# A change to a kernel

A Trainium2 kernel in Tile. Each change is traced through the code before it is run; then its result is given, and at the end why.

## The inputs

From the reference program:

~~~python
D_MODEL = 1024
BATCH = 1
SEQ = 512
DEPTH = 2
GRID_W = 64
CTX_LEN = 256
EPS = 1e-6
NEG = -1e30
Q_BLOCK = 128
ROPE_DIM = 64
ROPE_THETA = 10000.0
A_HEADS = 8
A_KV_HEADS = 2
A_HEAD_DIM = ROPE_DIM
A_WINDOW = 128
B_HEADS = 4
B_HEAD_DIM = ROPE_DIM
C_HEADS = 4
C_Q_RANK = 256
C_KV_RANK = 128
C_NOPE_DIM = 128
C_ROPE_DIM = ROPE_DIM
C_V_DIM = 128
D_HEADS = 8
D_HEAD_DIM = 64
D_WIN_ROWS = 8
D_WIN_COLS = 16
MIX_EVEN = A_HEADS * A_HEAD_DIM + B_HEADS * 2 * B_HEAD_DIM
MIX_ODD = C_HEADS * C_V_DIM + D_HEADS * D_HEAD_DIM
EVEN_SPLITS = (A_HEADS * A_HEAD_DIM, A_KV_HEADS * A_HEAD_DIM, A_KV_HEADS * A_HEAD_DIM, B_HEADS * 2 * B_HEAD_DIM, B_HEADS * 2 * B_HEAD_DIM, B_HEADS * 2 * B_HEAD_DIM, MIX_EVEN)
ODD_SPLITS = (C_Q_RANK, C_KV_RANK, C_ROPE_DIM, D_HEADS * D_HEAD_DIM, D_HEADS * D_HEAD_DIM, D_HEADS * D_HEAD_DIM, MIX_ODD)
IN_EVEN = sum(EVEN_SPLITS)
IN_ODD = sum(ODD_SPLITS)
HEAD_DIM = 64
LRU_WIDTH = 512
LRU_BLOCKS = 8
LRU_BLOCK = LRU_WIDTH // LRU_BLOCKS
def setup_inputs(seed=0):
    out = dict(first_inputs(seed))
    for name, value in second_inputs(seed + 1).items():
        if name != "x":
            out[name + "_2"] = value
    return out
def setup_inputs(seed=0):
    import zlib
    import numpy as np
    out = dict(_drawn_inputs(seed))
    spreads = {}
    factors = {'ev_norm_g': 6.452,
     'ev_b_ada': 2.707,
     'ev_a_sink': 8.0,
     'ev_b_lambda': 8.0,
     'ev_b_subln_g': 7.434,
     'od_norm_g': 8.0,
     'od_b_ada': 4.064,
     'od_c_q_norm_g': 8.0,
     'od_c_kv_norm_g': 8.0,
     'od_d_rpb': 8.0,
     'l0_norm_mix_2': 3.319,
     'l0_norm_ffn_2': 4.245,
     'l0_mod_b_2': 3.597,
     'l0_conv_b_2': 8.0,
     'l0_lru_ba_2': 8.0,
     'l0_lru_bx_2': 8.0,
     'l0_cmp_pe_k_2': 8.0,
     'l0_cmp_w1_k_2': 4.308,
     'l0_cmp_w2_k_2': 4.307,
     'l1_norm_mix_2': 5.349,
     'l1_norm_ffn_2': 4.345,
     'l1_mod_b_2': 5.687}
    for name, (base, spread) in spreads.items():
        noise = np.random.default_rng([zlib.crc32(name.encode()), seed]).standard_normal(out[name].shape)
        drawn = base * np.exp(spread * noise) if base else spread * noise
        out[name] = jnp.asarray(drawn.astype(out[name].dtype))
    for name, factor in factors.items():
        out[name] = (out[name] * factor).astype(out[name].dtype)
    return out
~~~

## The kernel

This version passes the check below. Parts that the changes do not touch are left out, as marked.

~~~python
import math
from contextlib import ExitStack
import numpy as np
import concourse.bass as bass
import concourse.tile as tile
from concourse import mybir
from concourse._compat import with_exitstack
F32 = mybir.dt.float32
F32R = mybir.dt.float32r
I32 = mybir.dt.int32
AF = mybir.ActivationFunctionType
ALU = mybir.AluOpType
AX = mybir.AxisListType
PSUM = bass.MemoryType.PSUM
P = 128
D = 1024
KT = D // P
S = 512
L = 256
NB = S // P
NEG = -1e30
# ... lines 22 to 38 left out
class Net:
    def __init__(self, ctx, tc, d, out):
        self.ctx, self.tc, self.nc, self.d, self.out = ctx, tc, tc.nc, d, out
        self.flip = 0
        self.fq, self.due, self.pend = [], 0.0, None
        self.pw = 772
        pool = lambda name, bufs, **kw: ctx.enter_context(tc.tile_pool(name=name, bufs=bufs, reuse_waits="tile", **kw))
# ... lines 46 to 51 left out
        self.psS = pool("psS", 2, space=PSUM)
        self.psT = pool("psT", 2, space=PSUM)
        self.psM = pool("psM", 2, space=PSUM)
    def mark(self, name, tiles):
        pass
    def slot(self):
        return self.xp.tile([P, S], F32, tag="x", name="x")
    def S(self):
        return self.psS.tile([P, 1024], F32, tag="S", name="psS")
    def raw(self):
        return self.wp.tile([P, 1024], F32, tag="raw", name="raw", bufs=4)
    def T(self):
        return self.psT.tile([P, 512], F32, tag="T", name="psT")
    def M(self):
        return self.psM.tile([P, 512], F32, tag="M", name="psM")
# ... lines 67 to 71 left out
    def copy(self, out, in_):
        self.flip ^= 1
        if self.flip:
            self.nc.scalar.activation(out, in_, AF.Copy)
        else:
            self.nc.vector.tensor_copy(out, in_)
# ... lines 78 to 86 left out
        raw = self.raw()
# ... lines 88 to 92 left out
    def mm3(self, out, lhs, rhs, start, stop):
        mm = self.nc.tensor.matmul
        (lh, ll), (rh, rl) = lhs, rhs
        mm(out, lhsT=lh, rhs=rh, start=start, stop=False)
        mm(out, lhsT=lh, rhs=rl, start=False, stop=False)
        mm(out, lhsT=ll, rhs=rh, start=False, stop=stop)
    def proj(self, outs, w, hs, m=P, nk=KT, k0=0, total=KT):
        H, Lo = w
        for k in range(nk):
            lhs = (H[:, k * m:(k + 1) * m], Lo[:, k * m:(k + 1) * m])
            for o, h in zip(outs, hs):
# ... lines 104 to 118 left out
    def bcast_rows(self, out, y, n):
        for b in range(n):
            self.nc.tensor.matmul(out[:, b * P:(b + 1) * P], lhsT=y[:, b:b + 1].to_broadcast([P, P]), rhs=self.ident,
                                  start=True, stop=True)
    def sumsq(self, acc, k, x, c0):
# ... lines 124 to 128 left out
        else:
            sq = self.slot()[:, :n]
            nc.scalar.activation(sq, x, AF.Square)
            nc.vector.tensor_add(a, a, sq)
    def colsum(self, acc):
        nb = acc.shape[-1] // P
        ss = self.T()[:, :nb]
# ... lines 136 to 147 left out
    def scaled(self, xs, bc, s, sh, out, c0, perm=False):
# ... lines 149 to 151 left out
        for k in range(KT):
            t = self.slot()[:, :n]
# ... lines 154 to 167 left out
    def out_proj(self, wload, parts, last, update, done, total=KT):
# ... lines 169 to 176 left out
        whole, split = parts
        for m in range(KT - last):
            chunk(m, whole)
        for p in split:
            for m in range(KT - last, KT):
                chunk(m, [p])
            done(p[0])
    def silu_cols(self, name, cols):
        nc = self.nc
        st = self.cp.tile([P, KT, 32], F32, tag=name, name=name)
        nc.gpsimd.memset(st, 0.0)
        for i, c in enumerate(cols):
            th = self.sp.tile([P, 8], F32, tag="th", name="th")
            nc.scalar.activation(th, self.vec(c), AF.Tanh, scale=0.5)
            nc.vector.scalar_tensor_tensor(th, th, 1.0, self.vec(c), op0=ALU.add, op1=ALU.mult)
            nc.vector.tensor_scalar(st[:, :, i], th, 0.5, None, op0=ALU.mult)
        return st
    def gemv(self, pre, chunks):
        nc = self.nc
        first = pre in ("ev", "od")
        W = self.d[pre + ("_w_ada" if first else "_mod_w")]
        st, ncond, dst = (self.st1, 2, self.mods[pre]) if first else (self.st2, 1, self.mods[pre])
        bias = self.vec(pre + ("_b_ada" if first else "_b"))
        def item(m):
            raw = self.raw()
            nc.sync.dma_start(out=raw, in_=W[m])
            ps = self.M()[:, :P]
            for k in range(KT):
                j = k % 4
                nc.tensor.matmul(ps[32 * j:32 * j + 32, :], lhsT=st[:, k, :], rhs=raw[:, k * P:(k + 1) * P],
                                 start=(k < 4), stop=(k >= 4))
            self.gtail()
            i = m % 4
            if not i:
                self.gsb = self.gp.tile([P, 4 * P], F32, tag="gsb", name="gsb")
            self.copy(self.gsb[:, i * P:(i + 1) * P], ps)
            if i == 3:
                self.gpend = lambda sb=self.gsb: tail(m - 3, sb)
        def tail(m, sb):
            tr = self.T()
            for i in range(4):
                nc.tensor.transpose(tr[:, i * P:(i + 1) * P], sb[:, i * P:(i + 1) * P], self.ident)
            v = tr.rearrange("p (c j r) -> p c r j", c=4, j=4)[:, :, 0:ncond, :]
            o = dst[:, m:m + 4, :]
            nc.vector.tensor_reduce(out=o, in_=v, op=ALU.add, axis=AX.X)
            nc.vector.tensor_add(o, o, bias[:, m:m + 4].unsqueeze(2).to_broadcast([P, 4, ncond]))
        return [(0.55, lambda m=m: item(m)) for m in chunks]
    def gtail(self):
        if self.gpend is not None:
            self.gpend()
            self.gpend = None
    def queue(self, *work):
        self.fq += work
    def load(self):
        return sum(c for c, _ in self.fq)
    def fill(self, budget):
        self.due += budget
        while self.fq and self.due > 0:
            self.pop()
    def pop(self):
        c, f = self.fq.pop(0)
        f()
        self.due -= c
# ... lines 240 to 245 stand in the diff
        self.gtail()
        self.due = 0.0
    def step(self, second):
        if self.pend is not None:
            self.pend()
        self.pend = second
    @staticmethod
    def mix(a, b):
        out, n = [], 0
        for i, x in enumerate(a):
            out.append(x)
            m = (i + 1) * len(b) // len(a)
            out += b[n:m]
            n = m
        return out + b[n:]
    def scale_cols(self, name, g, mod, c0, cond):
        s = self.cp.tile([P, KT], F32, tag=name, name=name)
        self.nc.vector.scalar_tensor_tensor(s, mod[:, c0:c0 + KT, cond], 1.0, g, op0=ALU.add, op1=ALU.mult)
        return s
    def rope(self, t, ps, c0, perm):
        nc = self.nc
        m, n = t.shape
        r = self.slot()[:m, :n]
        nc.vector.stream_shuffle(r, ps, mask=ROT)
        if perm:
            v = lambda a: a.rearrange("p (c r) -> p c r", r=8)
            w = lambda a: a.rearrange("p (r c) -> p c r", r=8)[:, c0 // 8:(c0 + n) // 8]
        else:
            v, w = lambda a: a, lambda a: a[:, c0:c0 + n]
        nc.vector.tensor_mul(v(t), v(ps), w(self.cos[:m]))
        nc.gpsimd.tensor_mul(v(r), v(r), w(self.sin[:m]))
        nc.vector.tensor_add(t, t, r)
    def stack(self, st, t, c0, scale):
        n = t.shape[-1]
        for i in range(2):
            a, b = slice(64 * i, 64 * i + 64), slice(64 - 64 * i, 128 - 64 * i)
            h, l = st[i][a, c0:c0 + n], st[i][b, c0:c0 + n]
            self.split(t[a], h, l, scale)
    def stacks(self, pool, n):
        return [pool.tile([P, n], F32R, tag="qst", name="qst") for _ in range(2)]
    def dups(self, pool, n, heads=2):
        return [[pool.tile([P, n], F32R, tag="kdup", name="kdup") for _ in range(2)] for _ in range(heads)]
    def dup(self, kd, t, c0):
        n = t.shape[-1]
        for i, (h, l) in enumerate(kd):
            a = slice(64 * i, 64 * i + 64)
            self.split(t[a], h[a, c0:c0 + n], l[a, c0:c0 + n])
    def spread(self, kd):
        for i, hl in enumerate(kd):
            a, b = slice(64 * i, 64 * i + 64), slice(64 - 64 * i, 128 - 64 * i)
            for t in hl:
                self.nc.gpsimd.dma_start(out=t[b], in_=t[a])
    def scores(self, out, q, k, c0, c1):
        mm = self.nc.tensor.matmul
        mm(out, lhsT=q, rhs=k[0][:, c0:c1], start=True, stop=False)
        mm(out, lhsT=q, rhs=k[1][:, c0:c1], start=False, stop=True)
    def soft_masked(self, ps, mask, w, l, init, sink=None):
        nc = self.nc
        p = self.ap.tile([P, self.pw], F32, tag="P", name="P")
        m = self.sp.tile([P, 1], F32, tag="m", name="m", bufs=8)
        e = w
        if sink is not None:
# ... lines 308 to 313 left out
    def soft(self, ps, w, l):
        nc = self.nc
        p = self.ap.tile([P, self.pw], F32, tag="P", name="P")
        m = self.sp.tile([P, 1], F32, tag="m", name="m", bufs=8)
# ... lines 318 to 320 left out
    def pv(self, items):
        nc = self.nc
        for g in range(0, len(items), 4):
            grp = items[g:g + 4]
            n = len(grp) * P
            tr = self.T()
            for i, it in enumerate(grp):
                nc.tensor.transpose(tr[:, i * P:(i + 1) * P], it[0], self.ident)
            pt = self.slot()
            self.copy(pt[:, :n], tr[:, :n])
            for i, it in enumerate(grp):
                nc.tensor.matmul(it[2], lhsT=it[1], rhs=pt[:, i * P:(i + 1) * P], start=it[3], stop=it[4])
# ... lines 333 to 336 left out
    def cut(hs, c0, n):
        return [(h[:, c0:c0 + n], l[:, c0:c0 + n]) for h, l in hs]
    def parts(self, wap, groups, sink, m=P):
        st = {}
        def part(i):
            if not i:
                st["w"] = self.loadw(wap)
            h, c0 = groups[i]
            ps = self.M()[:m, :h[0][0].shape[-1]]
            self.proj([ps], st["w"], [h], m=m)
            sink(c0, ps)
        return [(0.01015 * h[0][0].shape[-1], lambda i=i: part(i)) for i, (h, _) in enumerate(groups)]
    def tok_v(self, outs, wname, hs, res):
        st = {}
        def part(half, tb):
# ... lines 352 to 354 left out
            h, c0 = hs[tb]
# ... lines 356 to 363 left out
            self.copy(outs[tb][:, half * 256:half * 256 + 256], ps)
# ... lines 365 to 367 left out
    def setup(self):
# ... lines 369 to 371 left out
        self.ident = cp.tile([P, P], F32, tag="ident", name="ident")
        nc.sync.dma_start(out=self.ident, in_=d["ident"])
# ... lines 374 to 381 left out
    def even(self):
        nc, d, tc = self.nc, self.d, self.tc
        self.x_es = self.ctx.enter_context(ExitStack())
        with ExitStack() as es:
            pool = lambda name, bufs: es.enter_context(tc.tile_pool(name=name, bufs=bufs, reuse_waits="tile"))
# ... lines 387 to 389 left out
            self.xp = self.y_es.enter_context(tc.tile_pool(name="tmp", bufs=6, reuse_waits="tile"))
            self.yp = self.y_es.enter_context(tc.tile_pool(name="y32", bufs=8, reuse_waits="tile"))
# ... lines 392 to 397 left out
            acc, cacc = self.slot(), self.slot()
# ... lines 399 to 425 left out
            self.xp = self.x_es.enter_context(tc.tile_pool(name="x", bufs=13, side="right", reuse_waits="tile"))
            self.cx_es = ExitStack()
            cxp = self.cx_es.enter_context(tc.tile_pool(name="cx", bufs=8, reuse_waits="tile"))
            acc, cacc = self.slot(), cxp.tile([P, L], F32, tag="cacc", name="cacc", bufs=1)
# ... lines 430 to 436 left out
            def update(m, key, ps):
                if key == "x":
                    x = self.x[m] = self.slot()
# ... lines 440 to 459 left out
    def even_attn(self, hx, hc, mod):
# ... lines 461 to 463 left out
        hs = [(hx, 0), (hc, S)]
        hs_tok = [(hx, tb * P) for tb in range(NB)] + [(hc, tb * P) for tb in range(L // P)]
        with ExitStack() as es:
            pool = lambda name, bufs, e=es: e.enter_context(tc.tile_pool(name=name, bufs=bufs, reuse_waits="tile"))
            self.ap = pool("attn", 5)
            tpool = pool("evt", 2)
# ... lines 470 to 476 left out
            def roped(c0, ps):
                if c0 >= S:
                    return ps
                t = tpool.tile([P, S], F32, tag="t", name="t")
                self.rope(t, ps, c0, False)
                return t
            def q_parts(key, wap):
                def sink(c0, ps):
                    if not c0:
                        R[key, "st"] = self.stacks(qp, S + L)
                    self.stack(R[key, "st"], roped(c0, ps), c0, 0.125)
                return self.parts(wap, hs, sink)
            def k_parts(key, wap, kp):
# ... lines 490 to 495 left out
                return self.parts(wap, hs, sink)
            def g_parts(key, wap):
# ... lines 498 to 503 left out
                return self.parts(wap, hs, sink)
# ... lines 505 to 514 left out
            def v_sink(c0, ps):
                n = ps.shape[-1]
                t = tpool.tile([P, S], F32, tag="t", name="t")[:, :n]
                nc.scalar.activation(t, ps, AF.Copy)
                tr = self.T()
                for c in range(n // P):
                    nc.tensor.transpose(tr[:, c * P:(c + 1) * P], t[:, c * P:(c + 1) * P], self.ident)
                self.copy(va[:, c0 // P:(c0 + n) // P, :], tr[:, :n])
            self.queue(*k_parts("A", wi[0], kpA), *self.parts(wi[1], hs, v_sink))
            for j in range(2):
                self.queue(*q_parts(("A", j), wi[2 + 2 * j]), *g_parts(("A", j), wi[3 + 2 * j]))
            self.need(R, ("A", 0))
            def a_first(j, n):
                if n < NB:
                    lo, hi = max(0, n - 1) * P, min(NB, n + 2) * P
# ... lines 530 to 535 left out
                for i in range(2):
# ... lines 537 to 542 left out
                    if n >= NB:
# ... lines 544 to 567 left out
            for j in range(4):
                self.need(R, ("A", j))
                if 0 < j < 3:
                    self.queue(*q_parts(("A", j + 1), wi[4 + 2 * j]), *g_parts(("A", j + 1), wi[5 + 2 * j]))
                if j == 3:
                    self.queue(*q_parts(("B", 0), wi[10]), *g_parts(("B", 0), wi[12]))
# ... lines 574 to 576 left out
                for n in range(NB + 2):
# ... lines 578 to 584 left out
            def b_parts(h):
                return (q_parts(("B", h), wi[10 + 3 * h]) + k_parts(("B", h), wi[11 + 3 * h], kpB)
# ... lines 587 to 602 left out
            def b_first(h, n):
                kn = 6 if n < NB else 2
# ... lines 605 to 608 left out
                for i in range(2):
                    q = R[("B", h), "st"][i][:, n * P:(n + 1) * P]
                    sc = self.S()
                    if n < NB:
# ... lines 613 to 618 left out
            def b_second(h, n, y, sq, kn, w, ls, pr):
# ... lines 620 to 631 left out
                if n == NB + 1:
                    bc = self.rstd_rows(sq, 1.0 / P)
                    nc.vector.tensor_mul(y, y, bc)
            for h in range(4):
# ... lines 636 to 640 left out
                for n in range(NB + 2):
# ... lines 642 to 649 left out
    def soft_sink(self, ps, w, l, nsink):
        nc = self.nc
        p = self.ap.tile([P, self.pw], F32, tag="P", name="P")
        m = self.sp.tile([P, 1], F32, tag="m", name="m", bufs=8)
        e = self.sp.tile([P, 1], F32, tag="e", name="e", bufs=8)
# ... lines 655 to 660 left out
    def odd(self):
        nc, d, tc, c1 = self.nc, self.d, self.tc, self.c1
        with ExitStack() as es:
            pool = lambda name, bufs, e=es: e.enter_context(tc.tile_pool(name=name, bufs=bufs, reuse_waits="tile"))
# ... lines 665 to 670 left out
            tpool = pool("odt", 2, esM)
# ... lines 672 to 675 left out
            hs = [(hx, 0), (hc, S)]
# ... lines 677 to 679 left out
            def g_parts(j, wap):
# ... lines 681 to 684 left out
                return self.parts(wap, hs[:1], sink)
            mp = pool("mla", 1, esM)
            mp2 = pool("mla2", 2, esM)
            def small_norm(srcs, gains, n, dim, tag):
                acc = self.ap.tile([P, self.pw], F32, tag="P", name="P")[:, :n]
                nc.scalar.activation(acc, srcs[0], AF.Square)
                for t in srcs[1:]:
                    sq = self.slot()
# ... lines 693 to 703 left out
            ckv = self.ap.tile([P, self.pw], F32, tag="P", name="P")[:, :S + L]
# ... lines 705 to 708 left out
            def cq_sink(i):
                def sink(_, ps):
                    R["cq", i] = self.slot()
# ... lines 712 to 716 left out
            def kr_sink(c0, ps):
                if not c0:
                    t = tpool.tile([P, S], F32, tag="t", name="t")[:64]
# ... lines 720 to 725 left out
            def vm_part(tb):
# ... lines 727 to 732 left out
                self.copy(vm[tb], ps)
            qscale = 192.0 ** -0.5
            def qp_part(h):
# ... lines 736 to 739 left out
                t = tpool.tile([P, S], F32, tag="t", name="t")
# ... lines 741 to 761 left out
            pk, pr = self.parts(wi[0], hs[:1], ckv_sink), self.parts(d["od_w_kr"], hs[:1], kr_sink, m=64)
            self.queue(*pk, *pr, *self.parts(wi[1], hs[:1], cq_sink(0)), *self.parts(wi[2], hs[:1], cq_sink(1)),
                       *self.parts(wi[0], hs[1:], ckv_sink), *self.parts(d["od_w_kr"], hs[1:], kr_sink, m=64))
            self.queue(*[(0.65, lambda tb=tb: vm_part(tb)) for tb in range(6)], *m_parts(0))
            self.need(R, 0)
            def m_first(h, n):
# ... lines 768 to 771 left out
                mm = nc.tensor.matmul
                for c0, c1_ in ((0, S), (S, S + L)):
                    o = sc[:, c0:c1_]
                    mm(o, lhsT=qh[:, sl], rhs=knh[:, c0:c1_], start=True, stop=False)
                    mm(o, lhsT=qh[:, sl], rhs=knl[:, c0:c1_], start=False, stop=False)
                    mm(o, lhsT=ql[:, sl], rhs=knh[:, c0:c1_], start=False, stop=False)
                    mm(o, lhsT=qpe[:, sl], rhs=krd[0][0][:, c0:c1_], start=False, stop=False)
                    mm(o, lhsT=qpe[:, sl], rhs=krd[0][1][:, c0:c1_], start=False, stop=True)
# ... lines 780 to 789 left out
            for h in range(4):
# ... lines 791 to 793 left out
                for n in range(NB):
# ... lines 795 to 810 left out
            def q_parts(j, wap):
                def sink(_, ps):
                    R["q", j] = self.stacks(qp, S)
                    self.stack(R["q", j], ps, 0, 0.125)
                return self.parts(wap, hs[:1], sink)
            def k_parts(j, wap):
# ... lines 817 to 822 left out
                return self.parts(wap, hs, sink)
# ... lines 824 to 834 left out
            def d_parts(j):
                return ([(0.0, lambda: bias_part(j))] + q_parts(j, wi[7 + 3 * j]) + k_parts(j, wi[8 + 3 * j])
                        + g_parts(4 + j, wi[9 + 3 * j]))
            def d_first(j, n):
                lo, hi = max(0, n - 1) * P, min(NB, n + 2) * P
# ... lines 840 to 871 left out
            self.queue(*self.tok_v(vd, "od_w_vd", [(hx, tb * P) for tb in range(NB)] + [(hc, tb * P) for tb in range(L // P)],
                                   R), *d_parts(0))
            for j in range(4):
# ... lines 875 to 877 left out
                for n in range(NB):
# ... lines 879 to 889 left out
            self.cp = self.x_es.enter_context(tc.tile_pool(name="const2", bufs=1, side="right", reuse_waits="tile"))
# ... lines 891 to 900 left out
            def update(m, key, ps):
# ... lines 902 to 907 left out
                sq = self.slot()[:, :n]
# ... lines 909 to 937 left out
    def ffn(self, pre, h, gate, done):
        nc, d, tc = self.nc, self.d, self.tc
        NF = 22
        with ExitStack() as es:
            fp = es.enter_context(tc.tile_pool(name=pre + "ffn", bufs=1, reuse_waits="tile"))
            pieces = [[fp.tile([P, S], F32R, tag=f"p{i}", name=f"p{i}", bufs=NF) for i in range(2)] for _ in range(NF)]
            def hidden(f, c0, n):
                hs = [self.cut(h, c0, n)]
                pg = self.M()[:, :n]
                self.proj([pg], self.loadw(d[pre + "_wg"][f]), hs)
                sg = self.slot()[:, :n]
                nc.scalar.activation(sg, pg, AF.Silu)
                pu = self.S()[:, :n]
                self.proj([pu], self.loadw(d[pre + "_wu"][f]), hs)
# ... lines 952 to 970 left out
    def norm_to(self, s, sh):
        hs = []
        def done(acc, c0, n):
            if not c0:
                hs.extend(self.htiles(S))
            self.norm_part(self.x, acc, c0, n, s, sh, hs)
        return hs, done
# ... lines 978 to 983 left out
    def layer0(self):
# ... lines 985 to 990 left out
        with ExitStack() as es:
            pool = lambda name, bufs: es.enter_context(tc.tile_pool(name=name, bufs=bufs, reuse_waits="tile"))
# ... lines 993 to 995 left out
            tpool = pool("t0", 2)
# ... lines 997 to 1000 left out
            hs = [(h, 0)]
# ... lines 1002 to 1006 left out
            cmk = cp.tile([P, NB, 31], F32, tag="cmk", name="cmk")
            nc.sync.dma_start(out=cmk, in_=d["mask_cmp"])
# ... lines 1009 to 1026 left out
                w1 = [self.raw() for _ in range(2)]
                pz = self.M()[:, :62].rearrange("p (g i) -> p g i", g=2)
                for u in range(2):
                    nc.sync.dma_start(out=w1[u], in_=d["w1_" + nm][u])
                    t = R["c" + nm][u].rearrange("p (g c) -> p g c", g=2)
                    for j in range(8):
                        nc.tensor.matmul(pz, lhsT=w1[u][:, j * P:(j + 1) * P],
                                         rhs=t[:, :, 8 * u + j:8 * u + j + 8 * 30 + 1:8],
                                         start=(u + j == 0), stop=(u + j == 8))
                z = cp.tile([P, 62], F32, tag="z" + nm, name="z" + nm)
                nc.scalar.activation(z.rearrange("p (g i) -> p g i", g=2), pz, AF.Copy)
                R["g" + nm] = cp.tile([P, 62], F32, tag="gz" + nm, name="gz" + nm)
                self.gelu2(R["g" + nm], z, 62)
            def cmp_out(nm):
                gz = R["g" + nm]
                if nm == "k":
                    ps = self.M()[:, :62]
                    nc.tensor.matmul(ps, lhsT=w2k, rhs=gz, start=True, stop=True)
                    kc = cp.tile([P, 2, 32], F32, tag="kc", name="kc")
                    nc.gpsimd.memset(kc[:, :, 31:32], 0.0)
                    nc.vector.tensor_copy(kc[:, :, 0:31], ps.rearrange("p (g i) -> p g i", g=2))
                    R["kc"] = [cp.tile([P, 2, 32], F32R, tag=f"kc{i}", name=f"kc{i}") for i in range(2)]
                    self.split(kc, R["kc"][0], R["kc"][1], 0.5)
                else:
                    ps = self.M()[:31, :128]
                    for g in range(2):
                        nc.tensor.matmul(ps[:, 64 * g:64 * g + 64], lhsT=gz[:, 31 * g:31 * g + 31], rhs=w2v,
                                         start=True, stop=True)
                    R["vc"] = cp.tile([31, 2, 64], F32, tag="vcm", name="vcm")
                    nc.vector.tensor_scalar(R["vc"], ps.rearrange("p (g e) -> p g e", g=2), 0.5, None, op0=ALU.mult)
            def k_sink(nm):
                def sink(c0, ps):
                    if not c0:
                        R["k" + nm] = self.dups(kp, S)
                    self.dup(R["k" + nm], ps, c0)
                    if c0 + ps.shape[-1] == S:
                        self.spread(R["k" + nm])
                return sink
            def v_sink(nm):
                def sink(_, ps):
                    R["v" + nm] = self.tok_major(cp, tpool, ps, "v" + nm)
                return sink
            def gate_sink(_, ps):
                tg = tpool.tile([P, S], F32, tag="t", name="t")[:24]
                nc.scalar.activation(tg, ps, AF.Tanh, scale=0.5)
                tr = self.T()
                for n in range(NB):
                    nc.tensor.transpose(tr[:, n * 24:n * 24 + 24], tg[:, n * P:(n + 1) * P], self.ident[:24, :24])
                R["gt"] = cp.tile([P, NB, 8, 3], F32, tag="gts", name="gts")
                nc.vector.tensor_scalar(R["gt"].rearrange("p n h c -> p (n h c)"), tr[:, :96], 1.0, 0.5,
                                        op0=ALU.add, op1=ALU.mult)
            def q_parts(j):
                def sink(_, ps):
                    R["q", j] = self.stacks(qp, S)
                    self.stack(R["q", j], ps, 0, 0.125)
                return self.parts(wi[6 + j], hs, sink)
            gv = self.gemv("l1", range(48))
            lru = self.lru_parts(hs, wi, pool, ys)
            for c0 in (0, 256):
                hh = [(self.cut(h, c0, 256), c0)]
                self.queue(*self.parts(wi[2], hh, k_sink("s")), *self.parts(wi[3], hh, k_sink("w")),
                           *self.parts(wi[0], hh, cmp_sink("k")), *self.parts(wi[1], hh, cmp_sink("v")))
# ... lines 1089 to 1102 stand in the diff
            self.drain()
            self.mark("l0_y", [a for a, _ in ys])
            hf, done = self.norm_to(sf, shf)
            self.res_out(lambda m: [(self.loadw(d["l0_w_out"][m]), KT)], ys, gm, 4, done)
        self.mark("l0_mix", self.x)
        self.l1mods = self.second_mods("l1")
        self.h, done = self.norm_to(*self.l1mods[:2])
        self.ffn("l0", hf, gf, done)
        self.mark("l0", self.x)
    def tok_major(self, pool, tpool, ps, tag):
        nc = self.nc
        t = tpool.tile([P, S], F32, tag="t", name="t")
        nc.scalar.activation(t, ps, AF.Copy)
        tr = self.T()
        for c in range(NB):
            nc.tensor.transpose(tr[:, c * P:(c + 1) * P], t[:, c * P:(c + 1) * P], self.ident)
        v = pool.tile([P, NB, P], F32, tag=tag, name=tag)
        nc.vector.tensor_copy(v.rearrange("p c e -> p (c e)"), tr)
        return v
    def gelu2(self, out, z, n):
        nc = self.nc
        t = self.slot()[:, :n]
        nc.scalar.activation(t, z, AF.Square)
        nc.vector.tensor_scalar(t, t, GELU_C * 0.044715, GELU_C, op0=ALU.mult, op1=ALU.add)
        nc.vector.tensor_mul(t, t, z)
        nc.scalar.activation(t, t, AF.Tanh)
        nc.vector.scalar_tensor_tensor(out, t, 1.0, z, op0=ALU.add, op1=ALU.mult)
    def lru_parts(self, hs, wi, pool, ys):
        nc, d = self.nc, self.d
        lp = pool("lru", 1)
        lam = self.vec("lam")
        s = [self.sp.tile([P, 4], F32, tag=f"sp{i}", name=f"sp{i}") for i in range(2)]
        nc.scalar.activation(s[0], lam, AF.Abs)
        nc.scalar.activation(s[0], s[0], AF.Exp, scale=-1.0)
        nc.scalar.activation(s[0], s[0], AF.Ln, bias=self.ones, scale=1.0)
        nc.vector.tensor_scalar(s[1], lam, -1.0, 0.0, op0=ALU.mult, op1=ALU.max)
        sp4, nsp4 = (lp.tile([P, 4], F32, tag=f"sp4{i}", name=f"sp4{i}") for i in range(2))
        nc.vector.tensor_add(s[1], s[1], s[0])
        nc.vector.tensor_scalar(sp4, s[1], 4.0, None, op0=ALU.mult)
        nc.vector.tensor_scalar(nsp4, s[1], -4.0, None, op0=ALU.mult)
        hb = lp.tile([P, 8], F32, tag="hb", name="hb")
        nc.vector.tensor_scalar(hb[:, 0:4], self.vec("ba"), 0.5, None, op0=ALU.mult)
        nc.vector.tensor_scalar(hb[:, 4:8], self.vec("bx"), 0.5, None, op0=ALU.mult)
        cw = self.vec("conv_w").rearrange("p (k c) -> p k c", k=4)
        wg = lp.tile([P, 8, P], F32, tag="wg", name="wg")
        nc.sync.dma_start(out=wg, in_=d["lru_w"])
        st = {}
        def conv(c, ps):
            ax = lp.tile([P, S + 3], F32, tag="ax", name="ax")
            nc.gpsimd.memset(ax[:, 0:3], 0.0)
            nc.scalar.activation(ax[:, 3:], ps, AF.Copy)
            xc = lp.tile([P, S], F32, tag="xc", name="xc")
            nc.vector.tensor_scalar(xc, ax[:, 0:S], cw[:, 0, c:c + 1], self.vec("conv_b")[:, c:c + 1],
                                    op0=ALU.mult, op1=ALU.add)
            for k in range(1, 4):
                nc.vector.scalar_tensor_tensor(xc, ax[:, k:k + S], cw[:, k, c:c + 1], xc, op0=ALU.mult, op1=ALU.add)
            st[c] = ax, xc
        def recur(c):
            ax, xc = st[c]
            th = []
            for i in range(2):
                pg = self.M()
                nc.tensor.matmul(pg, lhsT=wg[:, 4 * i + c, :], rhs=xc, start=True, stop=True)
                t = lp.tile([P, S], F32, tag=f"th{i}", name=f"th{i}")
                nc.scalar.activation(t, pg, AF.Tanh, scale=0.5, bias=hb[:, 4 * i + c:4 * i + c + 1])
                th.append(t)
            t, u = th
            a = lp.tile([P, S], F32, tag="a", name="a")
            nc.scalar.activation(a, t, AF.Exp, scale=nsp4[:, c:c + 1], bias=nsp4[:, c:c + 1])
            nc.scalar.activation(t, t, AF.Tanh, scale=sp4[:, c:c + 1], bias=sp4[:, c:c + 1])
            a2 = self.slot()
            nc.vector.tensor_mul(a2, a, a)
            nc.vector.scalar_tensor_tensor(t, a2, 1.0, t, op0=ALU.add, op1=ALU.mult)
            nc.scalar.activation(t, t, AF.Sqrt, scale=0.25)
            nc.gpsimd.memset(t[:, 0:1], 0.5)
            nc.vector.scalar_tensor_tensor(u, u, 1.0, xc, op0=ALU.add, op1=ALU.mult)
            nc.vector.tensor_mul(u, u, t)
            nc.vector.tensor_tensor_scan(t, a, u, 0.0, op0=ALU.mult, op1=ALU.add)
            st[c] = ax, t
        def close(c, ps):
            ax, hs_ = st[c]
            g2 = ax[:, :S]
            self.gelu2(g2, ps, S)
            nc.vector.scalar_tensor_tensor(g2, g2, 0.5, hs_, op0=ALU.mult, op1=ALU.mult)
            self.split(g2, ys[c][0], ys[c][1])
        out = []
        for c in range(4):
            out += self.parts(wi[10 + 2 * c], hs, lambda _, ps, c=c: conv(c, ps))
            out.append((1.7, lambda c=c: recur(c)))
            out += self.parts(wi[11 + 2 * c], hs, lambda _, ps, c=c: close(c, ps))
        return out
    def nsa_cmp(self, j, R, cmk, tpool):
        nc = self.nc
        g = j // 2
        qs, (kch, kcl) = R["q", j], R["kc"]
        mm = nc.tensor.matmul
        ps = self.M()[:, :NB * 2 * 32].rearrange("p (n i c) -> p n i c", n=NB, i=2)
        for n in range(NB):
            for i in range(2):
                q = qs[i][:, n * P:(n + 1) * P]
                mm(ps[:, n, i, :], lhsT=q, rhs=kch[:, g, :], start=True, stop=False)
                mm(ps[:, n, i, :], lhsT=q, rhs=kcl[:, g, :], start=False, stop=True)
        pc = tpool.tile([P, NB, 2, 31], F32, tag="pc", name="pc")
        mx = self.sp.tile([P, NB, 2], F32, tag="cmx", name="cmx")
        for i in range(2):
            nc.vector.tensor_add(pc[:, :, i, :], ps[:, :, i, 0:31], cmk)
        nc.vector.tensor_reduce(out=mx, in_=pc, op=ALU.max, axis=AX.X)
        nc.vector.tensor_scalar(mx, mx, -BIG, None, op0=ALU.max)
        bc = lambda a: a.unsqueeze(3).to_broadcast([P, NB, 2, 31])
        nc.vector.tensor_sub(pc, pc, bc(mx))
        nc.scalar.activation(pc, pc, AF.Exp)
        lc = self.sp.tile([P, NB, 2], F32, tag="clc", name="clc")
        nc.vector.tensor_reduce(out=lc, in_=pc, op=ALU.add, axis=AX.X)
        nc.vector.tensor_scalar(lc, lc, 1e-30, None, op0=ALU.max)
        nc.vector.reciprocal(lc, lc)
# ... lines 1218 to 1238 stand in the diff
            w = (n + 1) * P
            ls = self.sp.tile([P, 2, 2], F32, tag="l4", name="l4")
            pr = []
            for i in range(2):
                q = qs[i][:, n * P:(n + 1) * P]
                sc = self.S()
                row = []
                for b, nm in enumerate("sw"):
                    s_ = sc[:, b * 512:b * 512 + w]
                    self.scores(s_, q, kds[nm][g], 0, w)
                    row.append(self.soft_masked(s_, self.caus[:, 512 - w:], w, ls[:, i, b:b + 1], self.big))
                pr.append(row)
            return w, ls, pr
        def second(n, w, ls, pr):
            rs = self.sp.tile([P, 2, 2], F32, tag="r4", name="r4")
            nc.vector.reciprocal(rs, ls)
# ... lines 1255 to 1263 stand in the diff
                    for c in range(n + 1):
                        items[i].append((p[:, c * P:(c + 1) * P], vts[nm][:, c, g * 64:g * 64 + 64], o, False,
                                         b == 1 and c == n))
            self.pv([it for z in zip(*items) for it in z])
            sl = slice(n * P, (n + 1) * P)
            self.split(O, y[0][:, sl], y[1][:, sl])
        per = self.load() / NB
        for n in range(NB):
            a = first(n)
            self.fill(per)
            self.step(lambda n=n, a=a: second(n, *a))
    def layer1(self):
        nc, d, tc = self.nc, self.d, self.tc
        sm, shm, gm, sf, shf, gf = self.l1mods
        h = self.h
        with ExitStack() as es:
            pool = lambda name, bufs: es.enter_context(tc.tile_pool(name=name, bufs=bufs, reuse_waits="tile"))
            yp = pool("y1", 1)
            self.ap = pool("attn1", 6)
            cp = pool("c1", 1)
            tpool = pool("t1", 2)
            kp = pool("kp1", 6)
            qp = pool("qp1", 16)
            ys = [[yp.tile([P, S], F32R, tag=f"y{j}{i}", name=f"y{j}{i}") for i in range(2)] for j in range(KT)]
            wi = d["l1_w_in"]
            hs = [(h, 0)]
            R = {}
            wx = cp.tile([P, NB, 8], F32, tag="wx", name="wx")
            def ki_sink(c0, ps):
                n = ps.shape[-1]
                if not c0:
                    R["ki"] = self.dups(kp, S, heads=1)
                self.dup(R["ki"], ps, c0)
                wt = tpool.tile([P, S], F32, tag="t", name="t")[64:72, :n]
                nc.scalar.activation(wt, ps[64:72], AF.Copy, scale=8.0 ** -0.5)
                tr = self.T()[:, :n // 16]
                for b in range(n // P):
                    nc.tensor.transpose(tr[:, b * 8:b * 8 + 8], wt[:, b * P:(b + 1) * P], self.ident[64:72, 64:72])
                nc.vector.tensor_copy(wx[:, c0 // P:(c0 + n) // P, :].rearrange("p n h -> p (n h)"), tr)
                if c0 + n == S:
                    self.spread(R["ki"])
            idx = {n: cp.tile([P, (n + 1) * P], F32, tag=f"idx{n}", name=f"idx{n}") for n in range(1, NB)}
            def qi_sink(j):
                def sink(c0, ps):
                    if not c0:
                        R["qi", j] = self.stacks(qp, S)
                    self.stack(R["qi", j], ps, c0, 1.0)
                return sink
            def idx_part(j):
                for i in range(2):
                    hd = 2 * j + i
                    for n in range(1, NB):
                        w = (n + 1) * P
                        s_ = self.S()[:, :w]
                        self.scores(s_, R["qi", j][i][:, n * P:(n + 1) * P], R["ki"][0], 0, w)
                        rl = tpool.tile([P, S], F32, tag="rl", name="rl", bufs=3)[:, :w]
                        nc.scalar.activation(rl, s_, AF.Relu, scale=0.125)
                        prev = self.caus[:, 512 - w:] if hd == 0 else idx[n]
                        nc.vector.scalar_tensor_tensor(idx[n], rl, wx[:, n, hd:hd + 1], prev, op0=ALU.mult, op1=ALU.add)
            masks = {0: self.caus[:, 384:], 1: idx[1], 2: idx[2], 3: idx[3]}
            def select(n):
                for r in range(16):
# ... lines 1326 to 1333 left out
            def v_sink(_, ps):
                R["v"] = self.tok_major(cp, tpool, ps, "vt")
            def q_parts(j):
                def sink(_, ps):
                    R["q", j] = self.stacks(qp, S)
                    self.stack(R["q", j], ps, 0, 0.125)
                    R[j] = True
                return self.parts(wi[6 + j], hs, sink)
            for c0 in (0, 256):
                hh = [(self.cut(h, c0, 256), c0)]
                self.queue(*self.parts(d["l1_w_ki"], hh, ki_sink, m=72), *self.parts(wi[0], hh, qi_sink(0)),
                           *self.parts(wi[1], hh, qi_sink(1)), *self.parts(wi[2], hh, qi_sink(2)))
            self.queue((2.0, lambda: idx_part(0)), *self.parts(wi[3], hs, qi_sink(3)),
                       (2.0, lambda: idx_part(1)), (2.0, lambda: idx_part(2)))
            self.queue(*self.parts(wi[4], hs, k_sink), (2.0, lambda: idx_part(3)), *self.parts(wi[5], hs, v_sink))
            self.queue(*q_parts(0), *q_parts(1))
# ... lines 1350 to 1374 left out
            for j in range(2, 8):
                self.queue(*q_parts(j))
            for n in range(NB):
                if n < NB - 1:
# ... lines 1379 to 1391 left out
        def done(acc, c0, n):
            sl = slice(c0, c0 + n)
            bc = self.rstd_rows(acc[:, sl], 1.0 / D)
            for m in range(KT):
                t = self.slot()[:, :n]
# ... lines 1397 to 1407 left out
    K, M = w.shape
# ... lines 1409 to 1414 left out
def _layout(i):
# ... lines 1416 to 1418 left out
    col = lambda v: np.asarray(v).reshape(-1, P).T
# ... lines 1420 to 1431 left out
    o["ident"] = np.eye(P, dtype=np.float32)
    o["x"] = i["x"][0].T.reshape(KT, P, S)
    o["ctx"] = i["ctx"][0].T.reshape(KT, P, L)
# ... lines 1435 to 1438 left out
    parts = [ka, va]
    for j in range(4):
        parts += [blk(qa, j), blk(g, j)]
    for j in range(4):
        parts += [blk(qb, j), blk(kb, j), blk(g, 4 + j)]
    o["ev_w_in"] = _chunks(cat(parts, axis=1))
# ... lines 1445 to 1450 left out
    ang = cat([ar, ar, ac, ac], axis=1).T
# ... lines 1452 to 1457 left out
    nxt = np.where(b <= a, 0, NEG).astype(np.float32)
    o["mask_mid"] = cat([z, z, prev, z, nxt], axis=1)
    o["mask_first"] = cat([z, z, z, nxt], axis=1)
    o["mask_causal"] = cat([z, z, z, nxt], axis=1)
# ... lines 1462 to 1464 left out
    parts = [ckv, cq] + [blk(g, j) for j in range(4)]
    for j in range(4):
        parts += [blk(qd, j), blk(kd, j), blk(g, 4 + j)]
    o["od_w_in"] = _chunks(cat(parts, axis=1))
# ... lines 1469 to 1495 left out
    ag, ax, q, kc, vc, ks, vs, kw, vw, gts = np.split(w, np.cumsum([512, 512, 512] + [128] * 6).tolist(), axis=1)
    parts = [kc, vc, ks, kw, vs, vw, q]
    for j in range(4):
        parts += [blk(ax, j), blk(ag, j)]
    o["l0_w_in"] = _chunks(cat(parts, axis=1))
    o["l0_w_gts"] = _flat(gts)
    for nm in "kv":
        o["pe_" + nm] = i[f"l0_cmp_pe_{nm}_2"].reshape(16, P).T
# ... lines 1504 to 1512 left out
    tq = np.arange(S).reshape(NB, P).T[:, :, None]
# ... lines 1514 to 1519 left out
def kernel(**inputs):
# ... lines 1521 to 1531 left out
    return np.ascontiguousarray(y.reshape(D, S).T)[None]
~~~

## The check

Each version is built for the chip and then run in the instruction-level simulator with its race detector on. The run must end, and the outputs must be finite and agree with the reference within bounds. A version can fail by a data race, a semaphore race, a deadlock, NaN or inf, wrong values, a read of memory that it has not written, or a refusal by the build. The simulator fills memory that was never written with NaN and refuses most reads of bytes that still belong to an earlier tile. Tile gives a tile its slot at its first write; tiles of one tag take their slots in the order in which the code first writes them, while other ready work may be reordered; a deadlock over slots is found when the kernel is built.

## Change 1, to the kernel above

~~~diff
--- before.py
+++ after.py
@@ -240,6 +240,7 @@
     def need(self, res, key):
         while key not in res:
             self.pop()
+        self.due = 0.0
     def drain(self):
         while self.fq:
             self.pop()
@@ -1089,14 +1090,12 @@
             self.queue((1.7, lambda: cmp_hidden("k")), (1.7, lambda: cmp_hidden("v")),
                        *self.parts(wi[4], hs, v_sink("s")), (0.2, lambda: cmp_out("k")),
                        *self.parts(wi[5], hs, v_sink("w")), (0.2, lambda: cmp_out("v")),
-                       *self.parts(d["l0_w_gts"], hs, gate_sink, m=24), *q_parts(0), (1.2, lambda: self.nsa_cmp(0, R, cmk, tpool)),
-                       *lru[0:1], (0.9, lambda: self.nsa_cmp2(0, R, tpool)))
+                       *self.parts(d["l0_w_gts"], hs, gate_sink, m=24), *q_parts(0), (1.2, lambda: self.nsa_cmp(0, R, cmk, tpool)))
             for j in range(4):
                 self.need(R, j)
-                nxt = lru[1:3] if not j else lru[3 * j:3 * j + 3]
+                nxt = lru[3 * j:3 * j + 3]
                 if j < 3:
-                    nxt = nxt[:-2] + [*q_parts(j + 1), (1.2, lambda j=j: self.nsa_cmp(j + 1, R, cmk, tpool)), nxt[-2],
-                                      (0.9, lambda j=j: self.nsa_cmp2(j + 1, R, tpool)), nxt[-1]]
+                    nxt[1:1] = [*q_parts(j + 1), (1.2, lambda j=j: self.nsa_cmp(j + 1, R, cmk, tpool))]
                 self.queue(*self.mix(nxt, gv[12 * j:12 * j + 12]))
                 self.nsa_pair(j, R, ys[4 + j])
             self.step(None)
@@ -1218,21 +1217,11 @@
         nc.vector.tensor_mul(lc, lc, R["gt"][:, :, 2 * j:2 * j + 2, 0])
         nc.vector.tensor_mul(pc, pc, bc(lc))
         R["pc", j] = pc
-    def nsa_cmp2(self, j, R, tpool):
-        ptc = tpool.tile([P, NB, 2, P], F32, tag="ptc", name="ptc", bufs=1)[:31]
-        for n0 in (0, 2):
-            tr = self.T()[:31]
-            for n in (n0, n0 + 1):
-                for i in range(2):
-                    o = ((n - n0) * 2 + i) * P
-                    self.nc.tensor.transpose(tr[:, o:o + P], R["pc", j][:, n, i, :], self.ident)
-            self.copy(ptc[:, n0:n0 + 2].rearrange("p n i q -> p (n i q)"), tr)
-        R["ptc", j] = ptc
         R[j] = True
     def nsa_pair(self, j, R, y):
         nc = self.nc
         g = j // 2
-        qs, vcm, gts, ptc = R["q", j], R["vc"], R["gt"], R["ptc", j]
+        qs, vcm, gts, pc = R["q", j], R["vc"], R["gt"], R["pc", j]
         kds, vts = {b: R["k" + b] for b in "sw"}, {b: R["v" + b] for b in "sw"}
         mm = nc.tensor.matmul
         def first(n):
@@ -1255,9 +1244,14 @@
             nc.vector.tensor_mul(rs, rs, gts[:, n, 2 * j:2 * j + 2, 1:3])
             O = self.O()[:, :P]
             items = [[], []]
+            tr = self.T()[:31, :2 * P]
+            for i in range(2):
+                nc.tensor.transpose(tr[:, i * P:(i + 1) * P], pc[:, n, i, :], self.ident)
+            pt = self.slot()[:31, :2 * P]
+            self.copy(pt, tr)
             for i in range(2):
                 o = O[64 * i:64 * i + 64, :]
-                mm(o, lhsT=vcm[:, g, :], rhs=ptc[:, n, i, :], start=True, stop=False)
+                mm(o, lhsT=vcm[:, g, :], rhs=pt[:, i * P:(i + 1) * P], start=True, stop=False)
                 for b, nm in enumerate("sw"):
                     p = pr[i][b]
                     nc.vector.tensor_scalar(p[:, :w], p[:, :w], rs[:, i, b:b + 1], None, op0=ALU.mult)
~~~

### Trace

1. Hunks.
 - `need` gains `self.due = 0.0`. It touches only the Python budget, and therefore the issue order in every layer that calls `need`.
 - The first queue in `layer0` ends at `nsa_cmp(0)`; `lru[0:1]` and `nsa_cmp2(0)` leave it.
 - In the `j` loop `nxt = lru[3 * j:3 * j + 3]`, with q and `nsa_cmp(j+1)` inserted at index 1.
 - `nsa_cmp2` goes, and with it the tag `ptc` (bufs=1) and two `T()` tiles per pair. `R[j] = True` now closes `nsa_cmp`.
 - `nsa_pair` reads `R["pc", j]`. `second` gains a `T()[:31, :2 * P]`, two transposes, a `slot()[:31, :2 * P]`, and a copy. The compressed matmul takes its rhs from `pt`.

2. Names. Is every key written before its first read? `nsa_cmp` sets `R["pc", j]` just before `R[j]`, and `need(R, j)` runs before `nsa_pair(j)`. `R["vc"]` comes from `cmp_out("v")` and `R["gt"]` from `gate_sink`, both queued ahead of `nsa_cmp(0)`. `R["q", 0]` comes from `q_parts(0)`, also ahead. No printed line reads `R["ptc", ...]` any more. The names hold.

3. The lru list. `hs` has one group, so each `parts` call gives one item and `lru` has 12 items: conv, recur, close for c = 0..3. The slices 0:3, 3:6, 6:9, 9:12 cover each once. For j < 3, `nxt` is conv, q, cmp, recur, close; for j = 3 it is conv, recur, close. `recur(c)` therefore follows `conv(c)`, which sets `st[c]`, and `close(c)` follows both. Tags `ax`, `xc`, `a`, `th0`, `th1` have one buffer each, and `conv(c+1)` is queued after `close(c)`, so each successor's first write follows every access to its predecessor in code order.

4. The life of `pc`. The tag `pc` takes the pool's two buffers (`tpool = pool("t0", 2)`). Earlier `pc` died in `nsa_cmp2`; now it lives until `second(3)` of its pair, which `step` defers into the next pair. Can the third `pc` be written while the code has not yet issued the last reads of the first? This needs the schedule of `fill`.
 - After `need`, due is 0. Part cost is 0.01015*512 = 5.1968. Load for j < 3 is 3*5.1968 + 1.2 + 1.7 + 12*0.55 = 25.0904, so `per` is 6.2726.
 - `mix` places gemv items by m = 2, 4, 7, 9, 12: conv, g, g, q, g, g, cmp, g, g, g, recur, g, g, close, g, g, g.
 - n=0: conv leaves 1.0758, then 0.5258, then -0.0242; stop. `step` then emits the previous pair's `second(3)`.
 - n=1: 6.2484; q leaves 1.0516, two g leave -0.0484.
 - n=2: 6.2242; cmp, g, g, g, recur, g, g leave 0.5742, close leaves -4.6226.
 - n=3: 1.65, three g; before the last one 0.55 remains, so rounding cannot strand it.

5. So `nsa_cmp(j+1)` is issued at n=2 of pair j, after `second(3)` of pair j-1 was emitted at n=0. `pc(j+1)` takes the slot of `pc(j-1)`, all of whose transposes are already in the code. First trip: `pc(0)` and `pc(1)` fill the two slots. Middle trip: `pc(2)` at pair 1, n=2, waits on `pc(0)` reads issued at pair 1, n=0. Last: `pc(3)` in pair 2 waits on `pc(1)`. Had an item been taken by `need` instead, `need(R, j+1)` would also come after `second(3)` of j-1. At most two are live, so no cycle arises over this tag.

6. PSUM for the new transposes. `pc[:, n, i, :]` is [128, 31], `self.ident` is [128, 128], output `tr[:, i * P:(i + 1) * P]` is [31, 128] fp32. Two of them fill 1 KiB of one 2 KiB bank of their own tile. The Trainium skill's page on PSUM says a start clears has_written bits for the bank but not data, and nothing accumulates in `tr`; the second transpose does not harm the first.

7. Could `T` slots form a cycle? psT has two. In `second` the order is the new `tr`, released after `self.copy(pt, tr)`, then the `pv` tiles. The copy needs only a `x` slot. `gtail` uses one `T` and releases it after its reduce. `self.O` is in left-out lines; should it share a two-buffer tag, its first write comes after the new `tr`, which the copy frees without needing O. Nothing waits backwards.

8. The `x` tag. `self.xp` has 13 buffers and eight hold `self.x`, leaving five. `pt` is written by the copy and released after two matmuls, before any `pv` slot is needed for its own progress. `recur`'s `a2` and `gelu2`'s `t` are short. There is room, and no `pt` is kept across a deferred `second`.

9. Operands. `vcm[:, g, :]` is [31, 64] on partitions 0..30; `pt[:, i * P:(i + 1) * P]` is [31, 128] on the same partitions; output is `O[64 * i:64 * i + 64, :]`. K is 31 on both, all F32. The copy writes exactly the 31 x 256 region that the matmuls read, so unfilled bytes of the slot are not touched. ScalarE or VectorE reads PSUM and writes SBUF, which both may do.

10. Values. The removed code laid `ptc[:, n, i, :]` as the transpose of `pc[:, n, i, :]`; the new `pt` column block i is the same transpose. `pc` is already multiplied by `bc(lc)`, gate included, in `nsa_cmp`. Accumulation: each `o` starts with start=True on its own 64 partitions, and `pv` items continue with start False and stop on `b == 1 and c == n`. The halves lie in different quadrants, so one start does not clear the other's bits.

11. The reset elsewhere. `need` is also called in `even_attn` and, among printed lines, `odd`. Formerly pops in `need` left debt, so later fills popped less; now they pop earlier. In `even_attn`, q and g parts of pair j+1 may now be issued amid pair j, while `R[..., "st"]` of pair j is still read by later `first` calls. That asks two pairs of stacks from `qp`, and two sets from `kpB`. Their buffer counts are in left-out lines, so this stays open. Printed facts: items keep their queue order, and `need` still guards each key. In the old regime some fills already occurred: after `need(("A", 0))` the debt is about 23.4, but later loads exceed the remaining debt. Interleaving is thus the intended mode, not a new one.

12. q stacks in `layer0`: `q(j+1)` at n=1 of pair j needs the slots of `q(j-1)`, whose last reads are in `first(3)` of pair j-1, already issued. In `layer1`, `qp` has 16.

13. The gemv tail: `gpend` is run by the next item or by `need`'s successors up to `drain`, which calls `gtail`; all 48 items are queued in slices of 12, in order. SBUF shrinks by the 4 KiB of `ptc`.

14. Weighing. The riskiest new access is the read of `pc(j)` in the deferred `second(3)`, against the rewrite by `pc(j+2)`; `self.step(...)` at n=0 of pair j+1 emits that read before the cmp item at n=2. The remaining doubt is a slot cycle in the earlier layers, where pool counts are not printed. The forecast is that the check should be met, with a build deadlock as the second possibility.

Verdict before the run: it passes the check (chance of passing: 83 in 100).

### Result

The version passed the check.

## Why change 1 passed

A near version deadlocked:

~~~text
DeadlockException: Deadlock detected!
Tile ptc_11418 (needed by I-11424, InstActivation from kernel.py::75) is waiting for a slot of tag 'ptc' (without tag= or offset=, a tile's tag is its name) of pool 't0' (bufs=1); all of that tag's slots are held by ptc_11121.
Tile psT_11454 (needed by I-11455, InstMatmult from kernel.py::218) is waiting for a slot of tag 'T' of pool 'psT' (bufs=2); all of that tag's slots are held by psT_11419, psT_11425.
[cut]
~~~

From that version to this one:

~~~diff
--- before.py
+++ after.py
@@ -1091,12 +1091,10 @@
                        *self.parts(wi[4], hs, v_sink("s")), (0.2, lambda: cmp_out("k")),
                        *self.parts(wi[5], hs, v_sink("w")), (0.2, lambda: cmp_out("v")),
-                       *self.parts(d["l0_w_gts"], hs, gate_sink, m=24), *q_parts(0), (1.2, lambda: self.nsa_cmp(0, R, cmk, tpool)),
-                       *lru[0:1], (0.9, lambda: self.nsa_cmp2(0, R, tpool)))
+                       *self.parts(d["l0_w_gts"], hs, gate_sink, m=24), *q_parts(0), (1.2, lambda: self.nsa_cmp(0, R, cmk, tpool)))
             for j in range(4):
                 self.need(R, j)
-                nxt = lru[1:3] if not j else lru[3 * j:3 * j + 3]
+                nxt = lru[3 * j:3 * j + 3]
                 if j < 3:
-                    nxt = nxt[:-2] + [*q_parts(j + 1), (1.2, lambda j=j: self.nsa_cmp(j + 1, R, cmk, tpool)), nxt[-2],
-                                      (0.9, lambda j=j: self.nsa_cmp2(j + 1, R, tpool)), nxt[-1]]
+                    nxt[1:1] = [*q_parts(j + 1), (1.2, lambda j=j: self.nsa_cmp(j + 1, R, cmk, tpool))]
                 self.queue(*self.mix(nxt, gv[12 * j:12 * j + 12]))
                 self.nsa_pair(j, R, ys[4 + j])
@@ -1220,19 +1218,9 @@
         nc.vector.tensor_mul(pc, pc, bc(lc))
         R["pc", j] = pc
-    def nsa_cmp2(self, j, R, tpool):
-        ptc = tpool.tile([P, NB, 2, P], F32, tag="ptc", name="ptc", bufs=1)[:31]
-        for n0 in (0, 2):
-            tr = self.T()[:31]
-            for n in (n0, n0 + 1):
-                for i in range(2):
-                    o = ((n - n0) * 2 + i) * P
-                    self.nc.tensor.transpose(tr[:, o:o + P], R["pc", j][:, n, i, :], self.ident)
-            self.copy(ptc[:, n0:n0 + 2].rearrange("p n i q -> p (n i q)"), tr)
-        R["ptc", j] = ptc
         R[j] = True
     def nsa_pair(self, j, R, y):
         nc = self.nc
         g = j // 2
-        qs, vcm, gts, ptc = R["q", j], R["vc"], R["gt"], R["ptc", j]
+        qs, vcm, gts, pc = R["q", j], R["vc"], R["gt"], R["pc", j]
         kds, vts = {b: R["k" + b] for b in "sw"}, {b: R["v" + b] for b in "sw"}
         mm = nc.tensor.matmul
@@ -1257,7 +1245,12 @@
             O = self.O()[:, :P]
             items = [[], []]
+            tr = self.T()[:31, :2 * P]
+            for i in range(2):
+                nc.tensor.transpose(tr[:, i * P:(i + 1) * P], pc[:, n, i, :], self.ident)
+            pt = self.slot()[:31, :2 * P]
+            self.copy(pt, tr)
             for i in range(2):
                 o = O[64 * i:64 * i + 64, :]
-                mm(o, lhsT=vcm[:, g, :], rhs=ptc[:, n, i, :], start=True, stop=False)
+                mm(o, lhsT=vcm[:, g, :], rhs=pt[:, i * P:(i + 1) * P], start=True, stop=False)
                 for b, nm in enumerate("sw"):
                     p = pr[i][b]
~~~

The easiest break is a one-slot tile rewritten from the filler queue while earlier `second` calls that read it are not yet issued. The message shows it: `ptc_11418` waits for the one slot, held by `ptc_11121`, while `psT_11419` and `psT_11425`, likely the two `tr` of `nsa_cmp2`, hold both `T` slots. `psT_11454`, likely a gemv-tail transpose, waits behind them.

By recount, with `self.due = 0.0` the near version takes `nsa_cmp2(j+1)` in the fill at n=2 of pair j. That fill precedes the `step` that emits `second(1)`, so `second(1)` to `second(3)` must still read the old `ptc`. The rest of the cycle is cut; likely those calls need `T`.

In the starting kernel the debt likely kept fills empty: about 52.7 against a pair-0 load of about 20.8. `need` then took `nsa_cmp2` with only `second(3)` outstanding, whose `ptc` matmuls precede its `pv` tiles.

Here `second` makes one `tr`, and `self.copy(pt, tr)` waits on no later code. What outlives the pair is `pc`, with two slots (`pool("t0", 2)`). `pc(j+1)` is issued at n=2 of pair j, after n=0 emitted `second(3)` of pair j-1. The slot rule comes from the check and the message.

On a chip. No chip run of this version is shown, and a pass in the simulator leaves that open.

The trace in hindsight. Steps 4, 5 and 7 decided it, with the right cause: 25.0904, 6.2726 and the fill results recount correctly, and the last old read comes before the new write. Step 11's debt of "about 23.4" does not follow: it counts the k, v and q items (23.3856), but the printed q sink sets only `R[key, "st"]`, so `need` cannot stop there; likely `g_parts` sets the key in left-out lines, which adds 5.1968 or 7.7952. Its "later loads exceed the remaining debt" is a guess, as further queue lines are left out. Steps 7, 11 and 12 lean on unseen `O`, `qp` and `kpB` counts; the pass settles that these make no slot deadlock here. The trace did not ask why `ptc` had to go, which the near run answers.

To carry over. When a change alters how early a software queue issues its items, replay the budget and check, for each tile written there, that the last reads of the tile whose slot it takes are already issued, or that those still to come wait on no slot that the item holds and on no work behind it, above all if the item holds PSUM slots while it waits.
